# A change to a kernel

A Trainium2 kernel in raw Bass for eight cores. Each change is traced through the code before it is run; then its result is given, and at the end why.

## The inputs

From the reference program:

~~~python
D_MODEL = 1024
BATCH = 1
SEQ = 1024
DEPTH = 1
CHUNK = 64
D_MIX = D_MODEL
D_CONV = D_MIX // 2
CONV_WIDTH = 3
N_HEADS = 8
HEAD_DIM = (D_MIX - D_CONV) // N_HEADS
D_ATTN = N_HEADS * HEAD_DIM
ROT_DIM = HEAD_DIM // 4
ROPE_THETA = 500000.0
IDX_HEADS = 4
IDX_DIM = 64
IDX_ROT_DIM = IDX_DIM // 4
INDEX_TOPK = 256
Q_BLOCK = 128
EPS = 1e-6
SPLIT_SIZES = (
    D_CONV, D_CONV, D_CONV, D_CONV,
    D_ATTN, D_ATTN, D_ATTN, D_ATTN,
    IDX_HEADS * IDX_DIM, IDX_DIM, IDX_HEADS,
)
PROJ_DIM = sum(SPLIT_SIZES)
kernel_name = "hybrid_shortconv_dsa_sandwich"
_drawn_inputs = setup_inputs
def setup_inputs(seed: int = 0) -> dict:
    key = jax.random.key(seed)
    ks = jax.random.split(key, 7)
    x = jax.random.normal(ks[0], (BATCH, SEQ, D_MODEL), jnp.float32)
    norm_pre_g = 1.0 + 0.05 * jax.random.normal(ks[1], (DEPTH, D_MODEL), jnp.float32)
    w_in = jax.random.normal(ks[2], (DEPTH, D_MODEL, PROJ_DIM), jnp.float32) * (D_MODEL ** -0.5)
    conv_w = jax.random.normal(ks[3], (DEPTH, CONV_WIDTH, D_CONV), jnp.float32) * (CONV_WIDTH ** -0.5)
    w_out = jax.random.normal(ks[4], (DEPTH, D_MIX, D_MODEL), jnp.float32) * (D_MIX ** -0.5)
    norm_post_g = 1.0 + 0.05 * jax.random.normal(ks[5], (DEPTH, D_MODEL), jnp.float32)
    return {"x": x, "norm_pre_g": norm_pre_g, "w_in": w_in, "conv_w": conv_w,
            "w_out": w_out, "norm_post_g": norm_post_g}
def setup_inputs(seed=0):
    import zlib
    import numpy as np
    out = dict(_drawn_inputs(seed))
    spreads = {}
    factors = {}
    for name, (base, spread) in spreads.items():
        noise = np.random.default_rng([zlib.crc32(name.encode()), seed]).standard_normal(out[name].shape)
        drawn = base * np.exp(spread * noise) if base else spread * noise
        out[name] = __import__('jax').numpy.asarray(drawn.astype(out[name].dtype))
    for name, factor in factors.items():
        out[name] = (out[name] * factor).astype(out[name].dtype)
    return out
~~~

## The kernel

This version passes the check below. Parts that the changes do not touch are left out, as marked.

~~~python
from contextlib import ExitStack
import numpy as np
import concourse.bass as bass
from concourse import mybir
F32 = mybir.dt.float32
F32R = mybir.dt.float32r
BF16 = mybir.dt.bfloat16
I32 = mybir.dt.int32
I16 = mybir.dt.int16
U16 = mybir.dt.uint16
ALU = mybir.AluOpType
ACT = mybir.ActivationFunctionType
CORES = 8
P = 128
SEQ, DM = 1024, 1024
TILES = SEQ // P
KB = DM // P
HALF = 512
CHUNK = 64
TOPK = 256
HEADS, HD = 8, 64
IH = 4
ROT = 16
RH = ROT // 2
DC = 512
CB = DC // P
TAPS = 3
HALO = TAPS - 1
OWN = P + HALO
IQC = IH * HD + IH
# ... lines 31 to 34 left out
SCALE = HD ** -0.5
IDX_SCALE = (HD ** -0.5) * (IH ** -0.5)
# ... lines 37 to 40 left out
Q_BLOCK, H_BLOCK, C_BLOCK, ZA_BLOCK, ZC_BLOCK, B_BLOCK = range(6)
BLOCK_COL = {"q": 4 * DC, "h": 0, "c": 2 * DC, "zc": 3 * DC, "b": DC, "za": 7 * DC}
Q_UNITS = tuple(range(2, 6))
# ... lines 44 to 67 stand in the diff
LOGITS = [(h, n) for h in range(IH) for n in range(2)]
def build(nc, t_in, out):
    ctx = ExitStack()
    base = [(nc.sbuf_base + 63) // 64 * 64]
    size = {F32: 4, F32R: 4, BF16: 2, I32: 4}
    def place(name, shape, dt, at=None):
        n = (size[dt] * int(np.prod(shape[1:])) + 31) // 32 * 32
        off = base[0] if at is None else at
        if at is None:
            base[0] += n
        assert off + n <= nc.sbuf_usable_end, (name, off, n, nc.sbuf_usable_end)
        return nc.alloc_sbuf_tensor_at(name, shape, dt, offset=off), off, off + n
    def sem(name):
        return ctx.enter_context(nc.semaphore(name))
    with ctx:
        xh, X, _ = place("xh", [P, KB, SEQ], F32R)
        xl, o_xl, x_end = place("xl", [P, KB, SEQ], F32R)
        xraw, _, _ = place("xraw", [P, KB, SEQ], F32, o_xl)
        KH, o_KH, _ = place("KH", [P, PAIRS, SEQ], F32R)
        KL, o_KL, _ = place("KL", [P, PAIRS, SEQ], F32R)
        KS, _, _ = place("KS", [P, PAIRS, SEQ], F32, o_KH)
        Kf, _, _ = place("Kf", [P, PAIRS, SEQ], F32, o_KL)
        sq, _, e = place("sq", [P, 2, SEQ], F32, o_KL)
        diag, _, _ = place("diag", [P, TILES, P], F32, o_KL)
# ... lines 92 to 114 stand in the diff
        sqj, _, _ = place("sqj", [P, DM], F32, o_kd)
        x_first, _, _ = place("x_first", [P, SEQ], F32, o_kd)
        kt, _, _ = place("kt", [P, SEQ], I32, o_kd)
        adm2, _, _ = place("adm2", [P, SEQ], F32, o_kd)
# ... lines 119 to 124 left out
        gp = small("gp", KB)
        taps, _, _ = place("taps", [P, CB, TAPS], F32)
        r2_diag, r2b = small("r2_diag", OWN), small("r2b", OWN)
        cosq, sinq = small("cosq", RH), small("sinq", RH)
        stdT, rstd = small("stdT", TILES), small("rstd", TILES)
# ... lines 130 to 133 left out
        cnt, below, ge, cm, cand = (small(n, 1) for n in ("cnt", "below", "ge", "cm", "cand"))
# ... lines 135 to 137 left out
        r1, r2 = small("r1", HEADS * RH), small("r2", HEADS * RH)
        wi2, _, e = place("wi2", [P, KB, P], F32R, o_V)
        kiraw, _, e = place("kiraw", [P, KB, HD], F32, e)
        iqh, o_iqh, e = place("iqh", [P, KB, IQC], F32R, e)
        iql, o_iql, e = place("iql", [P, KB, IQC], F32R, e)
        sq_third, _, _ = place("sq_third", [P, SEQ], F32, o_iqh)
        squares = (sq[:, 0, :], sq[:, 1, :], sq_third[:])
        iqraw, _, _ = place("iqraw", [P, KB, IQC], F32, o_iql)
        kk, o_kk, e = place("kk", [P, SEQ], F32, e)
        assert e <= o_V + (TILES - 1) * 2 * 4 * DC
        ks, _, _ = place("ks", [P, SEQ], F32, o_KL + (PAIRS - 1) * 4 * SEQ)
        kc, _, _ = place("kc", [P, SEQ], F32, o_kd)
        kiH, _, e = place("kiH", [P, SEQ], F32R, o_V)
        rl, _, e = place("rl", [P, 2, HALF], F32, e)
        adm, _, e = place("adm", [P, SEQ], F32, e)
        qiH, _, e = place("qiH", [P, IH, P], F32R, e)
        qiL, _, e = place("qiL", [P, IH, P], F32R, e)
        iq, _, e = place("iq", [P, (IH + 1) * HD], F32, e)
# ... lines 156 to 169 stand in the diff
        tz, _, e = place("tz", [P, DC], F32, e)
        gz, _, e = place("gz", [P, DC], F32, e)
        ga, _, e = place("ga", [P, DC], F32, e)
        yc, _, e = place("yc", [P, CB, P], F32, e)
        yf, _, e = place("yf", [P, PAIRS, P], F32, e)
        other, _, e = place("other", [P, 2, P], F32, e)
        yTh, _, e = place("yTh", [P, KB, P], F32R, e)
        yTl, _, e = place("yTl", [P, KB, P], F32R, e)
        assert e <= x_end
        oS, _, e = place("oS", [P, DM], F32, o_Pr)
        sqo, _, e = place("sqo", [P, DM], F32, e)
        xr, _, _ = place("xr", [P, DM], F32, o_xo)
        gP, _, _ = place("gP", [P, DM], F32, o_xo + 4 * DM)
        banks = ctx.enter_context(nc.psum_tensor("banks", [P, 8, HALF], F32))
# ... lines 184 to 194 stand in the diff
        x_first_loaded = [sem(f"x_first_loaded{n}") for n in range(2)]
        ki_w_loaded = [sem(f"ki_w_loaded{a}") for a in range(2)]
        iq_w_loaded = [sem(f"iq_w_loaded{a}") for a in range(2)]
# ... lines 198 to 205 stand in the diff
                half, second = divmod(K_UNITS.index(n), 2)
                return (S["k_psum"], 4 * half + 4) if second else (S["k_half"], half + 1)
            if n in V_UNITS:
                return (S["v_unit"], n - V_UNITS[0] + 1) if n < V_UNITS[-1] else (S["v_psum"], TILES)
            if n in OUT_UNITS:
                return S["out_unit"], n - OUT_UNITS[0] + 1
            b, j = next((b, us.index(n)) for b, us in OWN_UNITS.items() if n in us)
            return (S["own_unit"], 3 * b + j + 1) if j < 3 else (S["own_psum"], b + 1)
        def place_of(n):
            return n % RING if n < FIRST_TAIL else TAIL_PLACES[(n - FIRST_TAIL) % len(TAIL_PLACES)]
        def unit_raw(n):
            a = place_of(n)
            return wraw[:, a, :] if a < RING else more_raw[a - RING][:]
        def unit_lo(n):
            a = place_of(n)
            return wlo[:, a, :] if a < RING else more_lo[a - RING][:]
        def unit_hi(n):
# ... lines 223 to 232 stand in the diff
        def _(sp):
            def load_unit(n):
                if place_of(n) >= RING and n < FIRST_TAIL + len(TAIL_PLACES):
                    sp.wait_ge(*((S["bias_ready"], 1) if place_of(n) == RING else (S["k_rope"], 3 * PAIRS)))
                elif n >= RING:
                    sp.wait_ge(*released(max(m for m in range(n) if place_of(m) == place_of(n))))
                sp.dma_start(unit_raw(n), t_in["units"][n]).then_inc(unit_loaded[place_of(n)], 16)
            def load_x(k):
                sp.dma_start(xraw[:, k, :], t_in["xT"][k]).then_inc(x_loaded[k], 16)
            with nc.allow_non_contiguous_dma(reason="small tables"):
                sp.dma_start(x_first[:, 0:HALF], t_in["xT"][0][:, 0:HALF]).then_inc(x_first_loaded[0], 16)
                sp.dma_start(gp[:], t_in["gains"]).then_inc(S["gp_loaded"], 16)
                sp.dma_start(kiraw[:, 0:4, :], t_in["w_ki"][:, 0:4, :]).then_inc(ki_w_loaded[0], 16)
                sp.dma_start(x_first[:, HALF:SEQ], t_in["xT"][0][:, HALF:SEQ]).then_inc(x_first_loaded[1], 16)
                load_unit(0)
                for k in (1, 2, 3):
                    load_x(k)
                sp.dma_start(kiraw[:, 4:8, :], t_in["w_ki"][:, 4:8, :]).then_inc(ki_w_loaded[1], 16)
# ... lines 251 to 257 stand in the diff
                sp.dma_start(halo_row[0:HALO, :], t_in["halo_rows"]).then_inc(S["halo_loaded"], 16)
                for n in range(2, 5):
                    load_unit(n)
                sp.dma_start(rotC[:], t_in["rot"][0]).then_inc(S["tables_loaded"], 16)
                sp.dma_start(rotS[:], t_in["rot"][1]).then_inc(S["tables_loaded"], 16)
                sp.dma_start(cosq[:], t_in["rot_own"][0]).then_inc(S["tables_loaded"], 16)
                sp.dma_start(sinq[:], t_in["rot_own"][1]).then_inc(S["tables_loaded"], 16)
                sp.dma_start(taps[:], t_in["taps"]).then_inc(S["taps_loaded"], 16)
                load_unit(5)
                load_unit(6)
                sp.wait_ge(S["iq_psum"], 1)
# ... lines 269 to 300 left out
        def _(pool):
# ... lines 302 to 308 left out
            g.affine_select(out=ident[:], in_=ident[:], compare_op=ALU.not_equal, fill=1.0, base=0,
                            pattern=[[-1, P]], channel_multiplier=1).then_inc(S["ident_ready"], 1)
# ... lines 311 to 325 stand in the diff
                g.tensor_tensor(KS[:, b, :], KS[:, b, :], rotS[:], ALU.mult).then_inc(S["k_rope"], 1)
# ... lines 327 to 354 stand in the diff
            def three(acc, lh, ll, rh, rl_, first, last):
                mm(acc, lh, rh, start=first, stop=False)
                mm(acc, lh, rl_, start=False, stop=False)
                return mm(acc, ll, rh, start=False, stop=last)
            def k_job(cb, n, k, unit, kk_):
                wh = unit_hi(unit).rearrange("p (k c) -> p k c", k=4)[:, kk_, (cb % 2) * P:(cb % 2 + 1) * P]
                wl = unit_lo(unit).rearrange("p (k c) -> p k c", k=4)[:, kk_, (cb % 2) * P:(cb % 2 + 1) * P]
                cols = slice(n * HALF, (n + 1) * HALF)
                return three(pb[3 + 2 * (cb % 2) + n], wh, wl, xh[:, k, cols], xl[:, k, cols], k == 0, k == KB - 1)
# ... lines 364 to 366 left out
            for k in range(KB):
# ... lines 368 to 375 left out
                for n in range(2):
                    pe.wait_ge(S["x_lo"], 2 * k + n + 1 if k < 2 else k + 3)
                    cols = slice(n * HALF, (n + 1) * HALF)
# ... lines 379 to 386 left out
                for cb in range(2):
                    for n in range(2):
                        i = k_job(cb, n, k, k // 4, k % 4)
                        if k == KB - 1:
                            i.then_inc(S["k_psum"], 1)
                        elif k == 3 and cb == n == 1:
                            i.then_inc(S["k_half"], 1)
            pe.wait_ge(S["diag_ready"], 1)
            for n, b in enumerate((2, 7)):
                mm(pb[b], ones[:], diag[:, 4 * n:4 * n + 4, :].rearrange("p t s -> p (t s)"), start=True, stop=True).then_inc(S["rbc_psum"], 1)
            pe.wait_ge(S["rbc_ready"], 1)
            pe.wait_ge(S["xo_lo"], 1)
            for k in range(KB):
# ... lines 400 to 406 stand in the diff
                pe.wait_ge(*unit_is_split(n))
                hi, lo = unit_hi(n), unit_lo(n)
# ... lines 409 to 426 stand in the diff
                own_unit(Q_BLOCK, j, 7)
            def k_second(k):
                unit = K_UNITS[2 + k // 4]
                if k % 4 == 0:
                    pe.wait_ge(*unit_is_split(unit))
                for cb in (2, 3):
                    for n in range(2):
                        if k == 0:
                            pe.wait_ge(S["k_raw"], 2 * (cb - 2) + n + 1)
# ... lines 436 to 449 left out
            for j, (h, n) in enumerate(LOGITS):
                if j >= 3:
                    pe.wait_ge(S["relu_ready"], j - 2)
                cols = slice(n * HALF, (n + 1) * HALF)
# ... lines 454 to 465 left out
            def v_step(t, k):
# ... lines 467 to 474 left out
                rows = slice(t * P, (t + 1) * P)
# ... lines 476 to 478 left out
                cols = slice((k % 2) * HALF, (k % 2 + 1) * HALF)
                i = three(pb[b], xh[:, k, rows], xl[:, k, rows], unit_hi(n)[:, cols], unit_lo(n)[:, cols], k == 0, k == KB - 1)
                if k == KB - 1:
                    i.then_inc(S["v_psum"], 1)
                elif t == TILES - 1 and k % 2 == 1:
                    i.then_inc(S["v_unit"], 1)
            for t in range(TILES - 2):
                for k in range(KB):
                    v_step(t, k)
            for k in range(KB):
                for t in (TILES - 2, TILES - 1):
                    v_step(t, k)
            for kind, *at in PE_STEPS:
                a = at[0] if at else None
# ... lines 493 to 503 stand in the diff
                        pe.wait_ge(S["gated"], 2)
                    if a in CONV_BANK:
                        conv_unit(a, j)
                    else:
                        own_unit(a, j, 7)
                if kind == "S":
                    b0 = 5 * (a % 2)
                    blk, r = a // 2, HD * (a % 2)
# ... lines 512 to 518 stand in the diff
                    for n in range(2):
                        cols = slice(n * HALF, (n + 1) * HALF)
                        i = three(pb[b0 + n], QTh[r:r + HD, blk, :], QTl[r:r + HD, blk, :], KH[r:r + HD, blk, cols], KL[r:r + HD, blk, cols], True, True)
                    i.then_inc(S["s_psum"], 1)
# ... lines 523 to 529 stand in the diff
                        for jj in range(4):
                            j = 4 * hf + jj
                            i = nc.tensor.transpose(pb[2 + hf][:, jj * P:(jj + 1) * P], Pr[:, a % 2, j * P:(j + 1) * P], ident[:])
                        i.then_inc(S["t_psum"], 1)
                if kind == "O":
                    pe.wait_ge(S["t_lo"], a + 1)
                    if a % 2:
                        pe.wait_ge(S["o_summed"], a)
# ... lines 538 to 544 stand in the diff
                               PT[:, a % 2, j, :, :].rearrange("p s r -> p (s r)"), start=(j == 0), stop=(j == TILES - 1))
                    if a % 2:
                        pe.wait_ge(S["ga_scaled"], a + 1)
                        i = nc.tensor.transpose(pb[4][:, 2 * P:3 * P], ga[:, (a // 2) * P:(a // 2 + 1) * P], ident[:])
                    i.then_inc(S["o_psum"], 1)
                if kind == "Y":
                    pe.wait_ge(S["gated"], 3)
                    for b in range(CB):
                        i = nc.tensor.transpose(pb[7][:, b * P:(b + 1) * P], gz[:, b * P:(b + 1) * P], ident[:])
                    i.then_inc(S["gzT_psum"], 1)
                if kind == "F":
# ... lines 556 to 560 left out
                    for hf in range(2):
                        cols = slice(hf * HALF, (hf + 1) * HALF)
# ... lines 563 to 568 left out
        def _(act):
# ... lines 570 to 578 left out
            for k in range(KB):
                if k == 0:
                    for n in range(2):
                        cols = slice(n * HALF, (n + 1) * HALF)
# ... lines 583 to 589 left out
                if k == 1:
                    act.wait_ge(x_loaded[1], 16)
                    A(squares[1], xraw[:, 1, :], ACT.Square).then_inc(S["squares"], 1)
                    for n in range(2):
                        cols = slice(n * HALF, (n + 1) * HALF)
                        A(xh[:, 1, cols], xraw[:, 1, cols], ACT.Copy, scale=gp[:, 1:2]).then_inc(S["x_hi"], 1)
                    A(squares[0], x_first[:], ACT.Square).then_inc(S["squares"], 1)
                if k >= 2:
                    act.wait_ge(x_loaded[k], 16)
                    A(xh[:, k, :], xraw[:, k, :], ACT.Copy, scale=gp[:, k:k + 1]).then_inc(S["x_hi"], 1)
                    if k >= 3:
                        act.wait_ge(S["sq_step"], max(k - 3, 1))
                    A(squares[k % 3], xraw[:, k, :], ACT.Square).then_inc(S["squares"], 1)
# ... lines 603 to 610 stand in the diff
                A(iqh[:, 4 * a:4 * a + 4, :], iqraw[:, 4 * a:4 * a + 4, :], ACT.Copy).then_inc(S["iqw_hi"], 1)
            for n in (2, 3, 4):
# ... lines 613 to 615 left out
            A(sqj[:], xrow[:], ACT.Square, accum_out=ss[:, 0:1]).then_inc(S["own_squares"], 1)
            act.wait_ge(S["halo_loaded"], 16)
            act.wait_ge(S["own_squares"], 1)
            A(sqj[0:HALO, :], halo_row[0:HALO, :], ACT.Square, accum_out=ss[0:HALO, 1:2]).then_inc(S["own_squares"], 1)
            act.wait_ge(S["own_squares"], 2)
            A(std[:], ss[:], ACT.Sqrt, bias=eps[:], scale=1.0 / DM).then_inc(S["std_ready"], 1)
# ... lines 622 to 637 left out
            for n in range(2):
                cols = slice(n * HALF, (n + 1) * HALF)
# ... lines 640 to 654 left out
            def task(s):
                if s[0] == "H":
                    round_unit(int(s[1:]))
                if s[0] == "K":
                    b = int(s[1:])
                    act.wait_ge(S["k_rope"], 3 * b + 3)
                    A(KH[:, b, :], Kf[:, b, :], ACT.Copy).then_inc(S["k_hi"], 1)
                if s == "B":
                    act.wait_ge(S["r2_psum"], 1)
                    A(r2b[:], pb[7][:, 0:OWN], ACT.Copy).then_inc(S["r2_ready"], 1)
                if s[0] == "Q":
                    act.wait_ge(S["qT_psum"], 1)
                    A(QTh[:].rearrange("p b s -> p (b s)"), pb[7], ACT.Copy).then_inc(S["qT_hi"], 1)
                if s[0] == "V":
                    t = int(s[1:])
# ... lines 670 to 676 stand in the diff
            act.wait_ge(S["key_step"], 11)
            for step in range(2 * BITS + 1):
                for s in TASKS.get(step, ()):
                    task(s)
                if step == BITS:
                    act.wait_ge(S["search_step"], 1)
                    A(kd[:], key[:].bitcast(I16)[:, 1::2], ACT.Identity, bias=need[:], scale=65536.0).then_inc(S["kd_ready"], 1)
                if step < 2 * BITS:
                    low = step >= BITS
                    count(step, key[:, HALF:SEQ] if low else key[:, HALF:SEQ].bitcast(I16)[:, 1::2])
                if step == 2 * BITS - 1:
# ... lines 688 to 706 stand in the diff
                if kind == "tc":
                    act.wait_ge(S["own_psum"], ZC_BLOCK + 1)
                    act.wait_ge(S["gated"], 1)
                    A(tz[:], pb[7], ACT.Tanh, scale=half_rstd[:]).then_inc(S["tz_ready"], 1)
                if kind == "e":
                    act.wait_ge(S["s_masked"], a + 1)
                    A(Pr[:, a % 2, :], Pr[:, a % 2, :], ACT.Exp, bias=nmax[:, a:a + 1], scale=-1.0, accum_out=rsum[:, a:a + 1]).then_inc(S["p_ready"], 1)
                if kind == "t":
                    if a >= 2:
                        act.wait_ge(S["o_psum"], a - 1)
                    act.wait_ge(S["t_psum"], 2 * a + 2)
# ... lines 718 to 724 left out
                if kind == "y":
                    act.wait_ge(S["y_conv"], 1)
                    A(yTh[:, 0:CB, :], yc[:], ACT.Copy).then_inc(S["yc_hi"], 1)
            nc.scalar.preload_act_table(ACT.Sqrt)
            act.wait_ge(S["t_lo"], HEADS)
            act.wait_ge(S["ya_lo"], PAIRS)
            for n in range(2):
                act.wait_ge(S["out_psum"], n + 1)
                A(sqo[:, n * HALF:(n + 1) * HALF], pb[n], ACT.Square, accum_out=sso[:, n:n + 1]).then_inc(S["out_sq"], 1)
            act.wait_ge(S["out_step"], 1)
            A(stdo[:], sso[:, 2:3], ACT.Sqrt, bias=eps[:], scale=1.0 / DM).then_inc(S["out_std"], 1)
            act.wait_ge(S["out_ready"], 2)
            nc.scalar.dma_start(out[:, HALF:DM], oS[:, HALF:DM]).then_inc(S["stored"], 16)
# ... lines 738 to 746 stand in the diff
                v = src.rearrange("p (h d) -> p h d", d=HD)
                x1, x2 = v[:, :, 0:RH], v[:, :, RH:ROT]
                a, b = (r[:, 0:heads * RH].rearrange("p (h d) -> p h d", d=RH) for r in (r1, r2))
                V.tensor_tensor(a, x2, s, ALU.mult).then_inc(st, 1)
                V.tensor_tensor(b, x1, s, ALU.mult).then_inc(st, 1)
                dve.wait_ge(st, 2)
                V.tensor_tensor(x1, x1, c, ALU.mult).then_inc(st, 1)
                V.tensor_tensor(x2, x2, c, ALU.mult).then_inc(st, 1)
                dve.wait_ge(st, 4)
                V.tensor_tensor(x1, x1, a, ALU.subtract).then_inc(st, 1)
# ... lines 757 to 771 left out
                    V.tensor_tensor(wlo[:, 0, 0:FIRST], wraw[:, 0, 0:FIRST], whi[:, 0, 0:FIRST].bitcast(F32), ALU.subtract).then_inc(S["first_lo"], 1)
# ... lines 773 to 781 left out
                    V.tensor_tensor(sqsum[:], squares[0] if k == 1 else sqsum[:], squares[k % 3], ALU.add).then_inc(S["sq_step"], 1)
# ... lines 783 to 793 left out
            V.tensor_tensor(halo_rstd2[:], rstd_own[:, 1:2], rstd_own[:, 1:2], ALU.mult).then_inc(S["own_rstd"], 1)
# ... lines 795 to 800 left out
            for n in range(2):
                dve.wait_ge(S["ki_tmp"], n + 1)
                cols = slice(n * HALF, (n + 1) * HALF)
# ... lines 804 to 807 left out
            V.tensor_tensor(kk[0:HD, :], kk[0:HD, :], rbc[0:HD, :], ALU.mult).then_inc(S["ki_raw"], 1)
            dve.wait_ge(S["ki_raw"], 1)
            def scale_k(j):
                b, n = divmod(j, 2)
                cols = slice(n * HALF, (n + 1) * HALF)
                dve.wait_ge(S["k_psum"], j + 1)
                if j == 0:
                    dve.wait_ge(S["rbc_psum"], 2)
                    dve.wait_ge(S["own_squares"], 2)
                V.tensor_tensor(Kf[:, b, cols], pb[3 + 2 * (b % 2) + n], rbc[:, cols], ALU.mult).then_inc(S["k_raw"], 1)
# ... lines 818 to 823 stand in the diff
                scale_k(j)
            dve.wait_ge(S["tables_loaded"], 64)
            dve.wait_ge(S["ki_swapped"], 32)
            V.tensor_tensor(ks[0:ROT, :], ks[0:ROT, :], rotS[0:ROT, :], ALU.mult).then_inc(S["ki_rope"], 1)
            dve.wait_ge(S["ki_rope"], 2)
            V.tensor_tensor(kk[0:ROT, :], kc[0:ROT, :], ks[0:ROT, :], ALU.add).then_inc(S["ki_rope"], 2)
            dve.wait_ge(S["iq_ready"], 1)
            V.memset(iq[:, IH * HD:(IH + 1) * HD], 0.0)
            rotate(iq[:, 0:IH * HD], IH, S["iq_rope"])
            for n in range(2):
                cols = slice(n * HALF, (n + 1) * HALF)
# ... lines 835 to 840 left out
            V.tensor_scalar(r2_diag[:, HALO:OWN], ident[:], own, own, ALU.mult, ALU.mult).then_inc(S["r2_built"], 1)
            V.tensor_scalar(r2_diag[:, 0:HALO], ident[:, 0:HALO], halo_rstd2[:], None, ALU.mult).then_inc(S["r2_built"], 1)
# ... lines 843 to 856 left out
            V.scalar_tensor_tensor(key[:], key[:], 0.0, adm[:], ALU.add, ALU.min).then_inc(KEY_STEP, 1)
            dve.wait_ge(KEY_STEP, 9)
            V.tensor_scalar(kt[:], key[:].bitcast(I32), 31, 0x7fffffff, ALU.arith_shift_right, ALU.bitwise_and).then_inc(KEY_STEP, 1)
            dve.wait_ge(KEY_STEP, 10)
            V.tensor_tensor(key[:].bitcast(I32), key[:].bitcast(I32), kt[:], ALU.bitwise_xor).then_inc(KEY_STEP, 1)
            dve.wait_ge(KEY_STEP, 11)
            def task(s):
                if s[0] == "R":
# ... lines 865 to 870 stand in the diff
            SM = S["search_step"]
            sm = 0
            V.memset(cand[:], -0.5).then_inc(S["cand_ready"], 1)
            for step in range(2 * BITS + 1):
                for s in TASKS.get(step, ()):
                    task(s)
                if step == BITS:
                    dve.wait_ge(S["cand_ready"], BITS + 1)
                    V.tensor_scalar(need[:], cand[:], -65536.0, None, ALU.mult).then_inc(SM, 1)
# ... lines 880 to 884 left out
                    dve.sem_inc(S["cand_ready"], 1)
# ... lines 886 to 899 left out
                V.scalar_tensor_tensor(cand[:], ge[:], width, cm[:], ALU.mult, ALU.add).then_inc(S["cand_ready"], 1)
# ... lines 901 to 908 left out
            dve.wait_ge(S["below_ready"], 2 * BITS + 1)
            V.tensor_scalar(need[:], mC[:, SEQ - 1:SEQ], below[:], 0.5, ALU.add, ALU.mult).then_inc(st, 1)
            dve.wait_ge(st, at + 3)
            V.scalar_tensor_tensor(mE[:], mC[:], need[:], mE[:], ALU.is_le, ALU.mult).then_inc(st, 1)
            dve.wait_ge(st, at + 4)
            V.scalar_tensor_tensor(mE[:], key[:], cand[:], mE[:], ALU.is_le, ALU.subtract).then_inc(st, 1)
            dve.wait_ge(st, at + 5)
            dve.wait_ge(S["adm2_loaded"], 16)
            V.scalar_tensor_tensor(bias[:], mE[:], -BIG, adm2[:], ALU.mult, ALU.min).then_inc(S["bias_ready"], 1)
# ... lines 918 to 939 stand in the diff
                    for tap, to in ((2, cv), (1, cv1), (0, cv2)):
                        V.tensor_tensor(to[:], u[:, :, tap:tap + P], taps[:, :, tap:tap + 1].to_broadcast((P, CB, P)), ALU.mult).then_inc(CS, 1)
                    dve.wait_ge(CS, 2)
                    V.tensor_tensor(cv[:], cv[:], cv1[:], ALU.add).then_inc(CS, 1)
                    dve.wait_ge(CS, 4)
                    V.tensor_tensor(cv[:], cv[:], cv2[:], ALU.add).then_inc(CS, 1)
                if kind == "ga":
                    dve.wait_ge(S["tz_ready"], 1)
                    V.scalar_tensor_tensor(ga[:], tz[:], 1.0, pb[7], ALU.add, ALU.mult).then_inc(S["gated"], 1)
                    dve.wait_ge(S["gated"], 1)
                    V.tensor_scalar(ga[:], ga[:], half_rstd[:], None, ALU.mult).then_inc(S["ga_ready"], 1)
                if kind == "gz":
                    dve.wait_ge(S["tz_ready"], 2)
                    V.scalar_tensor_tensor(gz[:], tz[:], 1.0, pb[7], ALU.add, ALU.mult).then_inc(S["gated"], 1)
# ... lines 954 to 956 left out
                    V.scalar_tensor_tensor(gz[:], pb[7], half_rstd2[:], gz[:], ALU.mult, ALU.mult).then_inc(S["gated"], 1)
# ... lines 958 to 977 left out
                if kind == "o":
                    rows = slice(HD * (a % 2), HD * (a % 2) + HD)
# ... lines 980 to 994 left out
                    V.tensor_tensor(yc[:].rearrange("p b s -> p (b s)"), pb[7], cv[:].rearrange("p b s -> p (b s)"), ALU.mult).then_inc(S["y_conv"], 1)
# ... lines 996 to 1000 left out
            for n in range(2):
                cols = slice(n * HALF, (n + 1) * HALF)
# ... lines 1003 to 1010 left out
            for n in range(2):
                cols = slice(n * HALF, (n + 1) * HALF)
# ... lines 1013 to 1059 left out
~~~

## The check

Each version is built for the chip and then run in the instruction-level simulator with its race detector on. The run must end, and the outputs must be finite and agree with the reference within bounds. A version can fail by a data race, a semaphore race, a deadlock, NaN or inf, wrong values, a read of memory that it has not written, or a refusal by the build. The simulator fills memory that was never written with NaN and refuses most reads of bytes that still belong to an earlier tile.

## Change 1, to the kernel above

~~~diff
--- before.py
+++ after.py
@@ -44,24 +44,24 @@
 V_UNITS = tuple(range(8, 12))
 OWN_UNITS = {0: Q_UNITS, **{b: tuple(range(8 + 4 * b, 12 + 4 * b)) for b in range(1, 6)}}
 OUT_UNITS = tuple(range(32, 40))
+CONV_UNITS = OWN_UNITS[H_BLOCK] + OWN_UNITS[C_BLOCK]
 RING = 5
 FIRST_TAIL = V_UNITS[-1] + 2
 TAIL_PLACES = (6, 3, 4, 0, 1, 2, 5)
 FIRST = 2 * P
-LO_DVE = {15, 17, 19}
 def steps(text):
     names = [(word.rstrip(".0123456789"), word) for word in text.split()]
     return [(name, *(int(n) for n in word[len(name):].split(".") if n)) for name, word in names]
 SP_STEPS = steps("""w13 w14 w15 w16 w17 w18 w19 w20 w21 w22 w23 w24 w25 w26 w27 w28 w29 w30 w31 w32 w33 w34 w35 w36 w37 xr w38 w39""")
 PE_STEPS = steps("""W1.0 W1.1 W1.2 W1.3 W2.0 W2.1 W2.2 W2.3 S0 W3.0 S1 W3.1 S2 T0 W3.2 W3.3 S3 T1 O0 W4.0 S4 W4.1 O1 W4.2 T2 W4.3 S5
 T3 W5.0 W5.1 T4 O2 W5.2 O3 W5.3 S6 T5 Y S7 O4 T6 F0 O5 F1 T7 F2 O6 F3 O7 F4 F5 F6 F7""")
-ACT_STEPS = steps("""h14 h15 v5 h16 v6 v7 h17 h18 h19 hs h20 h21 h22 h23 hc h24 h25 h26 e0 e1 h27 t0 e2 ta h28 t1 o0 h29 e3 h30 o1
+ACT_STEPS = steps("""v5 v6 v7 h20 h21 h22 h23 h24 h25 h26 e0 e1 h27 t0 e2 ta h28 t1 o0 h29 e3 h30 o1
 h31 t2 h32 tc e4 t3 h33 h34 e5 o2 t4 h35 o3 h36 h37 t5 y e6 o4 h38 t6 e7 o5 t7 h39 o6 o7""")
-DVE_STEPS = steps("""l15 K1 K2 l17 K3 l19 hx u m0 m1 m2 p0 ga r0 r1 r2 m3 p1 o0 r3 cv o1 m4 p2 gz m5 p3 r4 r5 o2 p4 o3 gb m6 yq p5 y
+DVE_STEPS = steps("""v5 v6 v7 hx K1 K2 K3 u m0 m1 m2 p0 ga r0 r1 r2 m3 p1 o0 r3 cv o1 m4 p2 gz m5 p3 r4 r5 o2 p4 o3 gb m6 yq p5 y
 r6 m7 o4 p6 o5 r7 p7 o6 o7""")
-POOL_STEPS = steps("""l13 l14 v5 l16 v6 l18 l20 l21 l22 l23 l24 l25 v7 l26 l27 l28 l29 l30 l31 l32 l33 l34 l35 l36 l37 l38 l39""")
-TASKS = {2: ["Q"], 4: ["H11"], 8: ["R4", "R5"], 9: ["R6", "R7"], 10: ["K0"], 12: ["L0"], 13: ["H12"], 14: ["V0", "B"], 17: ["V1"], 19: ["K1"],
-         21: ["V2"], 23: ["K2"], 25: ["V3"], 28: ["K3"], 29: ["H13"], 30: ["V4"]}
+POOL_UNITS = tuple(range(20, 40))
+TASKS = {2: ["Q"], 4: ["H11"], 8: ["R4", "R5"], 9: ["R6", "R7"], 10: ["K0"], 12: ["L0"], 14: ["V0", "B"], 17: ["V1"], 19: ["K1"],
+         21: ["V2"], 23: ["K2"], 25: ["V3"], 28: ["K3"], 30: ["V4"]}
 V_BANK = (0, 1, 2, 3, 4, 5, 6, 7)
 IDX_BANKS = (0, 1, 2)
 CONV_BANK = {H_BLOCK: 0, C_BLOCK: 4}
@@ -92,23 +92,20 @@
         sqsum, _, e = place("sqsum", [P, SEQ], F32, e)
         xrow, _, e = place("xrow", [P, DM], F32, e)
         VP, o_V, _ = place("VP", [P, TILES, HEADS, 2, HD], F32R)
-        VR, _, _ = place("VR", [P, TILES, HEADS, 2, HD], F32, o_V)
         wlo, o_wlo, _ = place("wlo", [P, RING, 2 * HALF], F32R)
         wraw, _, _ = place("wraw", [P, RING, 2 * HALF], F32, o_wlo)
         whi, _, _ = place("whi", [P, RING, 2 * HALF], F32R)
         ident, _, _ = place("ident", [P, P], F32)
         ones, _, _ = place("ones", [P, P], F32)
-        rbc, _, _ = place("rbc", [P, SEQ], F32)
-        xo, o_xo, _ = place("xo", [P, KB, 2, OWN], F32R)
-        xoh, xol = xo[:, :, 0, :], xo[:, :, 1, :]
-        xo_raw, _, _ = place("xo_raw", [P, KB, 2, OWN], F32, o_xo)
-        xog = xo_raw[:, :, 1, :]
+        rbc, o_rbc, _ = place("rbc", [P, SEQ], F32)
+        bias, _, _ = place("bias", [P, SEQ], BF16, o_rbc)
+        xo, o_xo, _ = place("xo", [P, 2, KB, P], F32R)
+        xoh, xol = xo[:, 0, :, :], xo[:, 1, :, :]
+        xg, _, _ = place("xg", [P, KB, OWN], F32)
         rotC, o_rot, _ = place("rotC", [P, SEQ], F32)
         rotS, _, _ = place("rotS", [P, SEQ], F32)
         QTh, _, _ = place("QTh", [P, PAIRS, P], F32R)
         QTl, _, _ = place("QTl", [P, PAIRS, P], F32R)
-        junk, o_junk, _ = place("junk", [P, SEQ], BF16)
-        bias, _, _ = place("bias", [P, SEQ], BF16, o_junk)
         key, o_key, _ = place("key", [P, SEQ], F32)
         kd, o_kd, _ = place("kd", [P, SEQ], F32)
         halo_row, _, _ = place("halo_row", [P, DM], F32, o_key)
@@ -156,14 +153,13 @@
         last_v = o_V + (TILES - 1) * 2 * 4 * DC
         assert e <= o_kk
         qs, _, _ = place("qs", [P, DC], F32, last_v)
-        mE, _, o_mC = place("mE", [P, SEQ], F32, o_V + (TILES - 2) * 2 * 4 * DC)
+        mE, o_mE, o_mC = place("mE", [P, SEQ], F32, o_V + (TILES - 2) * 2 * 4 * DC)
+        junk, _, _ = place("junk", [P, SEQ], BF16, o_mE)
         mC, _, _ = place("mC", [P, SEQ], F32, o_mC)
         Pr, o_Pr, e = place("Pr", [P, 2, SEQ], F32, X)
         PT, o_PT, e = place("PT", [P, 2, TILES, 2, P], F32R, e)
         hT, _, e = place("hT", [P, CB, OWN], F32, e)
-        h_rest, _, e = place("h_rest", [P, CB, OWN], F32, e)
         u, _, e = place("u", [P, CB, OWN], F32, e)
-        c_rest, _, e = place("c_rest", [P, CB, OWN], F32, e)
         cv, _, e = place("cv", [P, CB, P], F32, e)
         cv1, _, e = place("cv1", [P, CB, P], F32, e)
         cv2, _, e = place("cv2", [P, CB, P], F32, e)
@@ -184,11 +180,11 @@
         pb = [banks[:, b, :] for b in range(8)]
         names = """gp_loaded tables_loaded xo_loaded halo_loaded own_loaded adm_loaded adm2_loaded taps_loaded xr_loaded gP_loaded
             ki_swapped stored consts_ready ident_ready swap_zeroed x_hi x_lo wi_hi wi_lo iqw_hi iqw_lo
-            w_hi w_lo_dve w_lo_pool xog_ready xo_hi xo_lo squares own_squares sq_step first_hi first_lo std_ready rstd_ready own_rstd
+            w_hi w_lo xg_ready xo_hi xo_lo squares own_squares sq_step first_hi first_lo std_ready rstd_ready own_rstd
             sums_psum diag_ready rbc_psum rbc_ready ki_psum ki_tmp ki_sum ki_raw ki_rope ki_hi ki_lo iq_psum iq_ready iq_rope qiT_psum qi_hi qi_lo
             logit_psum relu_ready key_step cand_ready below_ready search_step kd_ready sel_step bias_ready
-            k_half k_psum k_raw k_rope k_hi k_lo own_unit own_psum q_ready q_rope qT_psum qT_hi qT_lo v_psum v_unit v_raw v_hi v_lo
-            r2_built r2_psum r2_ready h_moved h_summed h_ready c_moved c_summed u_ready conv_step tz_ready gated y_conv ga_ready s_psum s_masked p_ready t_psum
+            k_half k_psum k_raw k_rope k_hi k_lo own_unit own_psum q_ready q_rope qT_psum qT_hi qT_lo v_psum v_unit v_hi v_lo
+            r2_built r2_psum r2_ready h_ready u_ready conv_step tz_ready gated y_conv ga_ready s_psum s_masked p_ready t_psum
             t_hi t_lo p_inv ga_scaled o_psum o_other o_step o_summed y_attn gzT_psum yc_hi yc_lo ya_hi ya_lo out_unit out_psum out_sq out_step out_std out_scaled out_ready""".split()
         S = {n: sem(n) for n in names}
         x_loaded = [sem(f"x_loaded{k}") for k in range(KB)]
@@ -198,8 +194,10 @@
         unit_loaded = [sem(f"unit_loaded{a}") for a in range(len(TAIL_PLACES))]
         k_swapped = [sem(f"k_swapped{a}") for a in range(PAIRS)]
         def v_parts(t):
-            raw, split = (v[:, t, :, :, :].rearrange("p (g r) s d -> p g (r s) d", r=2) for v in (VR, VP))
-            return raw[:, :, 1:3, :], split[:, :, 0:4:3, :], split[:, :, 1:3, :]
+            split = VP[:, t, :, :, :].rearrange("p (g r) s d -> p g (r s) d", r=2)
+            return split[:, :, 0:4:3, :], split[:, :, 1:3, :]
+        def v_psum(t):
+            return pb[V_BANK[t]].rearrange("p (g s d) -> p g s d", s=2, d=HD)
         block = ctx.enter_context(nc.Block())
         def released(n):
             if n in K_UNITS:
@@ -223,10 +221,9 @@
             a = place_of(n)
             return whi[:, a, :] if a < RING else more_hi[a - RING][:]
         def unit_is_hi(n):
-            return S["w_hi"], n + 1
+            return S["w_hi"], sum(1 for m in range(n + 1) if m not in CONV_UNITS)
         def unit_is_split(n):
-            on_dve = n in LO_DVE
-            return S["w_lo_dve" if on_dve else "w_lo_pool"], sum(1 for m in range(n + 1) if (m in LO_DVE) == on_dve)
+            return S["w_lo"], sum(1 for m in range(n + 1) if m not in CONV_UNITS)
         def unit_arrived(n):
             return unit_loaded[place_of(n)], 16 * sum(1 for m in range(n + 1) if place_of(m) == place_of(n))
         @block.sync
@@ -251,7 +248,7 @@
                 load_unit(1)
                 for k in (4, 5, 6, 7):
                     load_x(k)
-                sp.dma_start(xog, t_in["own_T"]).then_inc(S["xo_loaded"], 16)
+                sp.dma_start(xg[:], t_in["own_T"]).then_inc(S["xo_loaded"], 16)
                 for a in range(2):
                     sp.dma_start(iqraw[:, 4 * a:4 * a + 4, :], t_in["w_iq"][:, 4 * a:4 * a + 4, :]).then_inc(iq_w_loaded[a], 16)
                 sp.dma_start(xrow[:], t_in["own_rows"]).then_inc(S["own_loaded"], 16)
@@ -311,15 +308,15 @@
             g.memset(KS[:], 0.0).then_inc(S["swap_zeroed"], 1)
             def split_unit(n):
                 pool.wait_ge(*unit_is_hi(n))
-                g.tensor_tensor(unit_lo(n), unit_raw(n), unit_hi(n).bitcast(F32), ALU.subtract).then_inc(S["w_lo_pool"], 1)
+                g.tensor_tensor(unit_lo(n), unit_raw(n), unit_hi(n).bitcast(F32), ALU.subtract).then_inc(S["w_lo"], 1)
             pool.wait_ge(*unit_is_hi(0))
-            g.tensor_tensor(wlo[:, 0, FIRST:], wraw[:, 0, FIRST:], whi[:, 0, FIRST:].bitcast(F32), ALU.subtract).then_inc(S["w_lo_pool"], 1)
+            g.tensor_tensor(wlo[:, 0, FIRST:], wraw[:, 0, FIRST:], whi[:, 0, FIRST:].bitcast(F32), ALU.subtract).then_inc(S["w_lo"], 1)
             split_unit(1)
             pool.wait_ge(S["xo_loaded"], 16)
             pool.wait_ge(S["gp_loaded"], 16)
-            g.tensor_tensor(xog, xog, gp[:].unsqueeze(2).to_broadcast((P, KB, OWN)), ALU.mult).then_inc(S["xog_ready"], 1)
+            g.tensor_tensor(xg[:], xg[:], gp[:].unsqueeze(2).to_broadcast((P, KB, OWN)), ALU.mult).then_inc(S["xg_ready"], 1)
             pool.wait_ge(S["xo_hi"], 1)
-            g.tensor_tensor(xol, xog, xoh.bitcast(F32), ALU.subtract).then_inc(S["xo_lo"], 1)
+            g.tensor_tensor(xol, xg[:, :, HALO:OWN], xoh.bitcast(F32), ALU.subtract).then_inc(S["xo_lo"], 1)
             def rotate_k(b):
                 pool.wait_ge(S["tables_loaded"], 64)
                 pool.wait_ge(k_swapped[b], 64)
@@ -327,28 +324,15 @@
                 g.tensor_tensor(Kf[:, b, :], Kf[:, b, :], rotC[:], ALU.mult).then_inc(S["k_rope"], 1)
                 pool.wait_ge(S["k_rope"], 3 * b + 2)
                 g.tensor_tensor(Kf[:, b, :], Kf[:, b, :], KS[:, b, :], ALU.add).then_inc(S["k_rope"], 1)
-            def split_v(t):
-                raw, hi, lo = v_parts(t)
-                pool.wait_ge(S["v_raw"], t + 1)
-                g.tensor_scalar(hi, raw, 1.0, 1.0, ALU.mult, ALU.mult).then_inc(S["v_hi"], 1)
-                pool.wait_ge(S["v_hi"], t + 1)
-                g.tensor_tensor(lo, raw, hi.bitcast(F32), ALU.subtract).then_inc(S["v_lo"], 1)
             for n in range(2, 11):
                 split_unit(n)
             rotate_k(0)
             split_unit(11)
             rotate_k(1)
             rotate_k(2)
-            split_v(0)
             rotate_k(3)
-            split_unit(12)
-            for t in range(1, 5):
-                split_v(t)
-            for kind, n in POOL_STEPS:
-                if kind == "v":
-                    split_v(n)
-                if kind == "l":
-                    split_unit(n)
+            for n in POOL_UNITS:
+                split_unit(n)
         @block.tensor
         def _(pe):
             mm = nc.tensor.matmul
@@ -400,7 +384,7 @@
                 if k % 4 == 0:
                     pe.wait_ge(S["iqw_lo"], k // 4 + 1)
                 acc = pb[2][:, 0:IQC]
-                i = three(acc, xoh[:, k, HALO:OWN], xol[:, k, HALO:OWN], iqh[:, k, :], iql[:, k, :], k == 0, k == KB - 1)
+                i = three(acc, xoh[:, k, :], xol[:, k, :], iqh[:, k, :], iql[:, k, :], k == 0, k == KB - 1)
             i.then_inc(S["iq_psum"], 1)
             def own_unit(b, j, bank):
                 n = OWN_UNITS[b][j]
@@ -409,18 +393,15 @@
                 for kk_ in range(2):
                     k = 2 * j + kk_
                     cols = slice(kk_ * HALF, (kk_ + 1) * HALF)
-                    i = three(pb[bank], xoh[:, k, HALO:OWN], xol[:, k, HALO:OWN], hi[:, cols], lo[:, cols], k == 0, k == KB - 1)
+                    i = three(pb[bank], xoh[:, k, :], xol[:, k, :], hi[:, cols], lo[:, cols], k == 0, k == KB - 1)
                 i.then_inc(S["own_unit"] if j < 3 else S["own_psum"], 1)
             def conv_unit(b, j):
                 n = OWN_UNITS[b][j]
-                pe.wait_ge(*unit_is_split(n))
+                pe.wait_ge(*unit_arrived(n))
                 for k in (2 * j, 2 * j + 1):
-                    rows = xo[:, k, :, :].rearrange("p s r -> p (s r)")
                     for cb in range(CB):
                         cols = slice((k % 2) * HALF + cb * P, (k % 2) * HALF + (cb + 1) * P)
-                        acc = pb[CONV_BANK[b] + cb][:, 0:2 * OWN]
-                        mm(acc, unit_hi(n)[:, cols], rows, start=(k == 0), stop=False)
-                        i = mm(acc, unit_lo(n)[:, cols], rows, start=False, stop=(k == KB - 1))
+                        i = mm(pb[CONV_BANK[b] + cb][:, 0:OWN], unit_raw(n)[:, cols], xg[:, k, :], start=(k == 0), stop=(k == KB - 1))
                 i.then_inc(S["own_unit"] if j < 3 else S["own_psum"], 1)
             pe.wait_ge(S["rbc_ready"], 2)
             for j in range(4):
@@ -493,11 +474,11 @@
                 if kind == "W":
                     j = at[1]
                     if a == H_BLOCK and j == 0:
-                        pe.wait_ge(S["v_raw"], 4)
+                        pe.wait_ge(S["v_lo"], 4)
                     if a == C_BLOCK and j == 0:
-                        pe.wait_ge(S["v_raw"], TILES)
+                        pe.wait_ge(S["v_lo"], TILES)
                     if a == ZA_BLOCK and j == 0:
-                        pe.wait_ge(S["c_summed"], 1)
+                        pe.wait_ge(S["u_ready"], 1)
                     if a == ZC_BLOCK and j == 0:
                         pe.wait_ge(S["gated"], 1)
                     if a == B_BLOCK and j == 0:
@@ -512,7 +493,7 @@
                     if a == 0:
                         pe.wait_ge(S["qT_lo"], 1)
                     if a < 2:
-                        pe.wait_ge(S["c_summed"] if a else S["h_summed"], 1)
+                        pe.wait_ge(S["u_ready"] if a else S["h_ready"], 1)
                     pe.wait_ge(S["k_lo"], a // 2 + 1)
                     if a >= 2:
                         pe.wait_ge(S["s_masked"], a - 1)
@@ -523,7 +504,7 @@
                 if kind == "T":
                     pe.wait_ge(S["p_ready"], a + 1)
                     if a == 0:
-                        pe.wait_ge(S["h_summed"], 1)
+                        pe.wait_ge(S["h_ready"], 1)
                     for hf in range(2):
                         if a >= 1:
                             pe.wait_ge(S["t_lo"], a)
@@ -538,7 +519,7 @@
                     elif a:
                         pe.wait_ge(S["y_attn"], a // 2)
                     else:
-                        pe.wait_ge(S["c_summed"], 1)
+                        pe.wait_ge(S["u_ready"], 1)
                         pe.wait_ge(S["v_lo"], TILES)
                     for j in range(TILES):
                         i = mm(pb[4][:, 0:2 * P], VP[:, j, a, :, :].rearrange("p s d -> p (s d)"),
@@ -603,8 +584,8 @@
                 if k == 3:
                     round_ki(1)
                     round_unit(1)
-            act.wait_ge(S["xog_ready"], 1)
-            A(xoh, xog, ACT.Copy).then_inc(S["xo_hi"], 1)
+            act.wait_ge(S["xg_ready"], 1)
+            A(xoh, xg[:, :, HALO:OWN], ACT.Copy).then_inc(S["xo_hi"], 1)
             act.wait_ge(S["sq_step"], KB - 3)
             for a in range(2):
                 act.wait_ge(iq_w_loaded[a], 16)
@@ -670,7 +651,7 @@
                     act.wait_ge(S["v_psum"], t + 1)
                     if t >= TILES - 2:
                         act.wait_ge(S["bias_ready"], 1)
-                    A(v_parts(t)[0], pb[V_BANK[t]].rearrange("p (g s d) -> p g s d", s=2, d=HD), ACT.Copy, scale=rstd[:, t:t + 1]).then_inc(S["v_raw"], 1)
+                    A(v_parts(t)[0], v_psum(t), ACT.Copy, scale=rstd[:, t:t + 1]).then_inc(S["v_hi"], 1)
             def count(step, src):
                 act.wait_ge(S["cand_ready"], step + 1 + (step >= BITS))
                 A(junk[:, HALF:SEQ], src, ACT.Sign, scale=-1.0, bias=cand[:], accum_out=below[:]).then_inc(S["below_ready"], 1)
@@ -688,19 +669,13 @@
                     act.wait_ge(S["cand_ready"], 2 * BITS + 2)
                     act.wait_ge(S["below_ready"], 2 * BITS)
                     act.wait_ge(S["sel_step"], 3 * 2 * BITS)
-                    A(junk[:], key[:], ACT.Sign, scale=-1.0, bias=cand[:], accum_out=below[:]).then_inc(S["below_ready"], 1)
+                    A(bias[:], key[:], ACT.Sign, scale=-1.0, bias=cand[:], accum_out=below[:]).then_inc(S["below_ready"], 1)
             for kind, *at in ACT_STEPS:
                 a = at[0] if at else None
                 if kind == "v":
                     task(f"V{a}")
                 if kind == "h":
                     round_unit(a)
-                if kind == "hs":
-                    act.wait_ge(S["own_psum"], H_BLOCK + 1)
-                    A(h_rest[:], banks[:, 0:CB, OWN:2 * OWN], ACT.Copy).then_inc(S["h_moved"], 1)
-                if kind == "hc":
-                    act.wait_ge(S["own_psum"], C_BLOCK + 1)
-                    A(c_rest[:], banks[:, CB:2 * CB, OWN:2 * OWN], ACT.Copy).then_inc(S["c_moved"], 1)
                 if kind == "ta":
                     act.wait_ge(S["own_psum"], ZA_BLOCK + 1)
                     A(tz[:], pb[7], ACT.Tanh, scale=half_rstd[:]).then_inc(S["tz_ready"], 1)
@@ -738,9 +713,6 @@
         @block.vector
         def _(dve):
             V = nc.vector
-            def rest_of_unit(n):
-                dve.wait_ge(*unit_is_hi(n))
-                V.tensor_tensor(unit_lo(n), unit_raw(n), unit_hi(n).bitcast(F32), ALU.subtract).then_inc(S["w_lo_dve"], 1)
             def rotate(src, heads, st):
                 c = cosq[:].unsqueeze(1).to_broadcast((P, heads, RH))
                 s = sinq[:].unsqueeze(1).to_broadcast((P, heads, RH))
@@ -818,6 +790,12 @@
             def rest_of_k(b):
                 dve.wait_ge(S["k_hi"], b + 1)
                 V.tensor_tensor(KL[:, b, :], Kf[:, b, :], KH[:, b, :].bitcast(F32), ALU.subtract).then_inc(S["k_lo"], 1)
+            def rest_of_v(t):
+                hi, lo = v_parts(t)
+                dve.wait_ge(S["v_hi"], t + 1)
+                for s in range(2):
+                    i = V.scalar_tensor_tensor(lo[:, :, s, :], v_psum(t)[:, :, s, :], rstd[:, t:t + 1], hi[:, :, s, :].bitcast(F32), ALU.mult, ALU.subtract)
+                i.then_inc(S["v_lo"], 1)
             dve.wait_ge(S["own_squares"], 2)
             V.tensor_tensor(kc[0:ROT, :], kk[0:ROT, :], rotC[0:ROT, :], ALU.mult).then_inc(S["ki_rope"], 1)
             for j in range(4):
@@ -865,6 +843,8 @@
                     scale_k(int(s[1:]))
                 if s[0] == "L":
                     rest_of_k(int(s[1:]))
+                if s[0] == "V":
+                    rest_of_v(int(s[1:]))
                 if s[0] == "Q":
                     dve.wait_ge(S["qT_hi"], 1)
                     V.tensor_tensor(QTl[:].rearrange("p b s -> p (b s)"), pb[7], QTh[:].bitcast(F32).rearrange("p b s -> p (b s)"), ALU.subtract).then_inc(S["qT_lo"], 1)
@@ -918,22 +898,18 @@
             CS = S["conv_step"]
             for kind, *at in DVE_STEPS:
                 a = at[0] if at else None
-                if kind == "l":
-                    rest_of_unit(a)
                 if kind == "K":
                     rest_of_k(a)
+                if kind == "v":
+                    rest_of_v(a)
                 if kind == "hx":
-                    dve.wait_ge(S["h_moved"], 1)
-                    V.tensor_tensor(hT[:], banks[:, 0:CB, 0:OWN], h_rest[:], ALU.add).then_inc(S["h_summed"], 1)
-                    dve.wait_ge(S["h_summed"], 1)
+                    dve.wait_ge(S["own_psum"], H_BLOCK + 1)
                     dve.wait_ge(S["r2_ready"], 1)
-                    V.tensor_tensor(hT[:], hT[:], r2b[:].unsqueeze(1).to_broadcast((P, CB, OWN)), ALU.mult).then_inc(S["h_ready"], 1)
+                    V.tensor_tensor(hT[:], banks[:, 0:CB, 0:OWN], r2b[:].unsqueeze(1).to_broadcast((P, CB, OWN)), ALU.mult).then_inc(S["h_ready"], 1)
                 if kind == "u":
-                    dve.wait_ge(S["c_moved"], 1)
-                    V.tensor_tensor(u[:], banks[:, CB:2 * CB, 0:OWN], c_rest[:], ALU.add).then_inc(S["c_summed"], 1)
-                    dve.wait_ge(S["c_summed"], 1)
+                    dve.wait_ge(S["own_psum"], C_BLOCK + 1)
                     dve.wait_ge(S["h_ready"], 1)
-                    V.tensor_tensor(u[:], u[:], hT[:], ALU.mult).then_inc(S["u_ready"], 1)
+                    V.tensor_tensor(u[:], banks[:, CB:2 * CB, 0:OWN], hT[:], ALU.mult).then_inc(S["u_ready"], 1)
                 if kind == "cv":
                     dve.wait_ge(S["taps_loaded"], 16)
                     dve.wait_ge(S["u_ready"], 1)
~~~

### Trace

1. Hunks in order.
- Constants: `CONV_UNITS` (12 to 19) added, `LO_DVE` removed. `ACT_STEPS`, `DVE_STEPS`, `POOL_UNITS` and `TASKS` lose the roundings and splits of 12 to 19; the DVE gains v5 to v7.
- Placement: `VR` goes, `bias` moves onto `rbc`, `xo` becomes [P,2,KB,P], `xg` [P,KB,OWN] is new, `junk` moves onto `mE`, `h_rest` and `c_rest` go.
- Semaphores: `w_lo_dve`/`w_lo_pool` become `w_lo`; `v_raw`, the moved and the summed names go.
- `v_parts`, `v_psum`, `unit_is_hi`, `unit_is_split` are rewritten.
- SP: own_T lands in `xg`. Pool: `xg` scaling, no `split_v`, units 20 to 39.
- PE: new `xoh` slices, raw `conv_unit`, waits renamed.
- ACT: V high part straight into `VP`; last Sign writes `bias`; `hs`, `hc` go.
- DVE: `rest_of_v`; `hx` and `u` read PSUM directly.

2. Do the split counts still match? ACT rounds units 0 to 11, then h20 onward. `unit_is_hi(11)` gives 12 and `unit_is_hi(20)` gives 13. Pool increments `w_lo` once for unit 0, once for unit 1, then for 2 to 10, 11 and 20 to 39. `unit_is_split(20)` = 13, the thirteenth increment; for 39 it is 32, the last. One engine makes each series in order.

3. The raw unit waits. FIRST_TAIL is 13, so unit 12 is at 12 % 5 = 2 and 13 to 19 are at 6,3,4,0,1,2,5. `unit_arrived(12)` counts 2, 7, 12: 48. Unit 13 waits 16. Unit 18 at place 2 waits 64, and its load waits `released(12)` = `own_unit` 4, posted by PE after W1.0. Thus no later DMA can fill the count of an earlier wait. Unit 19 loads after `bias_ready` 1, with wait 16. The raw bytes stay raw, because neither pool nor DVE splits 12 to 19 any more, and unit 20 overwrites place 6 only after `own_unit` 5 from W1.1.

4. Is the conv matmul legal and ordered? Stationary is `unit_raw(n)[:, cols]`, F32 [128,128]; moving is `xg[:, k, :]`, F32 [128,130]; output is 130 fp32 columns of one bank. Both operands are F32, as in the `ones`/`diag` product. k = 0 starts each of four banks, k = 7 stops; k = 2j, 2j+1 over j = 0..3 covers 0 to 7. Each bank holds one group, so no `first_mm` clears another's bits. `xg` is scaled in place with `xg_ready`; PE waited `xo_lo` 1, which pool posts after `xo_hi`, which ACT posts after `xg_ready`. The halo columns 0:2 are scaled too.

5. The new `xo`: [P,2,KB,P] is 8192 bytes. `xr` and `gP` at `o_xo` and `o_xo + 4*DM` cover exactly 8192. `xoh[:, k, :]` is [128,128], equal to the old HALO:OWN slice, and the ACT source `xg[:, :, HALO:OWN]` has the same shape.

6. V shapes. `split` is [P,4,4,64]; index 0:4:3 takes 0 and 3 (high), 1:3 takes 1 and 2 (low). `v_psum(t)` is [P,4,2,64]. For s = 0 the low slot is head even, s-slot 1; for s = 1 it is head odd, s-slot 0, matching the old raw placement. DVE takes one PSUM input, one SBUF input and a [P,1] scalar, all from partition 0. The PSUM page of the Trainium skill permits only one tensor input from PSUM, and this holds. The result is psum*rstd minus rounded(psum*rstd), finite and right.

7. Only the second of the two low writes increments `v_lo`. Is the first covered? Both sit in the DVE queue, which the PSUM page of the Trainium skill calls strict FIFO, and the VectorE page says the next op waits for the pipe to empty; a consumer on PE waiting 8 sees both finished.

8. PSUM order for V. ACT reads bank t and posts `v_hi`; DVE waits t + 1, then reads the same bank, so the two readers do not meet. PE writes banks 0..3 for H after `v_lo` 4, and 4..7 for C after `v_lo` 8. H results: `hx` reads 0..3 after `own_psum` 2; S0 (banks 0,1) and T0 (2,3) wait `h_ready`. C: W3.0 (bank 7), S1 (5,6) and O0 (4) wait `u_ready`. All consumers of those banks are behind the DVE read. `h_ready` and `u_ready` have one increment each.

9. Can the added DVE waits lock? At step 14 DVE has finished step 13, so ACT's count 13 is out and ACT reaches V0 at step 14 without a later `cand_ready`. V0 needs `v_psum` 1: unit 11 rounded at step 4, split by pool after `rotate_k(0)`. Middle trip, V2 at step 21: ACT likewise runs tasks before count 21. V4 at 30: same. After the search, v5, v6, v7 stand first on both engines; v6 needs `bias_ready`, posted before `DVE_STEPS`. Then W2.0 gets `v_lo` 8; `hx` waits W1.3, which needs units 12 to 15 only: loads wait `k_rope` 12, `v_unit` 1 and 2.

10. ACT now holds h20..h26 before e0. h26 (place 5) needs unit 19 released, `own_psum` 3 from W2.3, before S0 in `PE_STEPS`. h25 needs `released(18)`, also W2. h27 (place 6) needs W3.0, which waits `u_ready` and the split of 20; DVE reaches `u` after K1..K3, whose `k_hi` came by step 28. No cycle.

11. `junk` on `mE`, bytes 24576 to 26624 of V. `kk` runs 22784 to 26880, so it overlaps. Is `kk` still live? ACT's first count follows `key_step` 11, after the logits, which consume the finished index keys. V tile 6 is also there, but ACT waits `bias_ready` for t >= 6. The final Sign could have met DVE writing `mE`; it now writes `bias`. The last junk count is `below_ready` 2*BITS, which precedes the final candidate. Where DVE first writes `mE` is left out.

12. `bias` on `rbc`: the last printed reader is `scale_k(7)` at DVE step 9. ACT writes at step 2*BITS - 1 after `cand_ready` 2*BITS+2 from the same DVE queue. DVE rewrites `bias` after `below_ready` 2*BITS+1. Closed.

13. Space. The growth is +4160 (`xg`) -128 (`xo`) -2048 (`junk`) = 1984 bytes. Visible large tensors: xh, xl, KH, KL 98304; VP 32768; wlo, whi 40960; ident, ones 1024; rbc 4096; xo 8192; xg 4160; rotC, rotS 8192; QTh, QTl 4096; key, kd 8192: 209984. Printed small ones add 32+64+1088+64+64+160+512 = 1984, giving 211968 against about 212992 usable. Several small tensors and the base are left out; some 1000 bytes remain for them. The total cannot be formed; at 32 bytes each about thirty would fit.

14. Removed names: `VR`, `xog`, `o_junk`, `h_rest`, `v_raw` and the moved and summed semaphores have no remaining printed use.

15. Weighing: no fault followed from printed lines. The riskiest access is `junk` over `mE` and `kk`, closed by `act.wait_ge(S["key_step"], 11)` and by the last Sign going to `bias[:]`. The space sum is the main remaining risk, as a build refusal. The forecast is a pass.

Verdict before the run: it passes the check (chance of passing: 81 in 100).

### Result

The version passed the check. It also gave the right result on a Trainium2 chip.

## Why change 1 passed

A near version failed with a data race:

~~~text
RaceCondition: Single-core race (core 0)
WRITE(junk_135) without proper synchronization with prior op WRITE(mE_134) which is DVE instruction #216, but this WRITE is only synchronized with DVE instructions through #215.
Prior Instruction I-2234 : DVE TensorScalarPtr wait:S[cand_ready]>=34 out=[dt.float32@mE_134_set:[[1024, 128], [1, 1024]]] in=[dt.float32@key_74_set:[[1024, 128], [1, 1024]], dt.float32@cand_108_set:[[1, 128], [1, 1]]] op0=AluOpType.is_equal reverse0=False op1=AluOpType.bypass reverse1=False apply_transpose=False is_tensor_scalar_addr=False is_scalar_tensor_tensor=False is_tensor_tensor_scan=False negate_second_output=False  update:S[sel_step]++1
[cut]
~~~

From that version to this one:

~~~diff
--- before.py
+++ after.py
@@ -670,5 +670,5 @@
                     act.wait_ge(S["below_ready"], 2 * BITS)
                     act.wait_ge(S["sel_step"], 3 * 2 * BITS)
-                    A(junk[:], key[:], ACT.Sign, scale=-1.0, bias=cand[:], accum_out=below[:]).then_inc(S["below_ready"], 1)
+                    A(bias[:], key[:], ACT.Sign, scale=-1.0, bias=cand[:], accum_out=below[:]).then_inc(S["below_ready"], 1)
             for kind, *at in ACT_STEPS:
                 a = at[0] if at else None
~~~

The riskiest point is the search's last Sign on ACT. The change puts `junk` on `mE`'s bytes: `junk, _, _ = place("junk", [P, SEQ], BF16, o_mE)`.

In the near version that Sign writes `junk[:]`, the first 2048 bytes of `mE`. Its printed waits end at `cand_ready` 2*BITS + 2 and `sel_step` 3*2*BITS. The message shows DVE #216, an `is_equal` into `mE`, itself waiting for `cand_ready>=34` and then raising `sel_step`. ACT is ordered only through #215. Both writers may therefore start from the same final candidate. The message names this pair, and the rule is the detector's: two writes of the same bytes by two different engines need a wait between them.

Here the Sign reads the same `key` and `cand` but writes `bias[:]`, placed on `rbc` by `place("bias", [P, SEQ], BF16, o_rbc)`. DVE's last printed `rbc` reads precede that candidate. DVE's own write of `bias` follows `dve.wait_ge(S["below_ready"], 2 * BITS + 1)`, which the Sign raises. The two writes of `bias` are thus ordered, and `mE` is left to DVE.

Before the change `junk` had its own place, shared only with `bias`, so the same Sign could not touch `mE`. The partial counts still write `junk`, but they end before the last candidate, by ACT's `below_ready` 2*BITS count.

The trace in hindsight. Step 11 decided it: "The final Sign could have met DVE writing `mE`; it now writes `bias`". Step 12 closed the new place on `rbc`.

No printed number is false. Step 7 rests in part on a weak basis: beside the strict FIFO it cites the pipe drain, which the VectorE page calls a start-to-start gap and not a data-visibility fence. The simulator and the chip run showed no harm from it. Step 9's list of load waits leaves out that of unit 12, behind the K units.

Step 11 left open where DVE first writes `mE`; the near version's message shows one such write, after `cand_ready` 34, but does not say that it is the first. Step 13 left the space total open; the build settles it.

To carry over. When a scratch buffer is moved onto another tensor's bytes, check every writer of the scratch, including a last full-width discarded output, against the first write of the tensor beneath. Two engines released by the same semaphore count are not ordered with each other.
